# A change to a kernel

A Trainium2 kernel in raw Bass. Each change is traced through the code before it is run; then its result is given, and at the end why.

## The inputs

From the reference program:

~~~python
D_MODEL = 1024
BATCH = 1
SEQ = 512
DEPTH = 1
MIX_WIDTH = D_MODEL
A_HEADS = 4
A_DV = MIX_WIDTH // 2 // A_HEADS
A_DK = A_DV // 2
B_HEADS = 4
B_DV = MIX_WIDTH // 2 // B_HEADS
B_DK = B_DV // 2
A_QK = A_HEADS * A_DK
A_V = A_HEADS * A_DV
B_QK = B_HEADS * B_DK
B_V = B_HEADS * B_DV
GLA_RANK = 16
GLA_GATE_TEMP = 16.0
CONV_W = 3
D_FF = 2816
CHUNK = 64
EPS = 1e-6
IN_WIDTHS = (2 * A_QK, A_V, A_V, 4 * A_HEADS, B_QK, B_QK, B_V, B_V, 2 * GLA_RANK)
IN_COLS = 2 * A_QK + A_V + A_V + 4 * A_HEADS + B_QK + B_QK + B_V + B_V + 2 * GLA_RANK
DEPTH_2 = 2
N_EVEN = (DEPTH_2 + 1) // 2
N_ODD = DEPTH_2 // 2
MEM_LEN = 256
XA_HEADS = 4
XA_HEAD_DIM = D_MODEL // XA_HEADS
POOL_W = D_MODEL // 2
POOL_WINDOWS = (2, 4, 8, 16)
N_POOL_GROUPS = len(POOL_WINDOWS)
POOL_GROUP = POOL_W // N_POOL_GROUPS
CONV_W_2 = D_MODEL // 2
CONV_K = 31
MLA_HEADS = 16
QK_NOPE = 64
QK_ROPE = 32
V_HEAD = 64
Q_LORA = 384
KV_LORA = 256
ROPE_THETA = 10000.0
Q_BLOCK = 128
FFN_CONV_K = 3
NEG = -1e30
def setup_inputs(seed=0):
    out = dict(first_inputs(seed))
    for name, value in second_inputs(seed + 1).items():
        if name != "x":
            out[name + "_2"] = value
    return out
def setup_inputs(seed=0):
    import zlib
    import numpy as np
    out = dict(_drawn_inputs(seed))
    spreads = {}
    factors = {'mlstm_conv_b': 3.42,
     'gla_b': 8.0,
     'ffn_conv_b': 4.706,
     'norm_mix_g_2': 8.0,
     'norm_xa_g_2': 8.0,
     'norm_mem_g_2': 8.0,
     'norm_ffn_g_2': 8.0,
     'ffn_conv_b_2': 8.0,
     'pool_scale_2': 8.0,
     'conv_dw_b_2': 22.59,
     'conv_ln_g_2': 21.65,
     'conv_ln_b_2': 30.372,
     'mla_q_norm_g_2': 8.0,
     'mla_kv_norm_g_2': 8.0,
     'final_norm_g_2': 8.419}
    for name, (base, spread) in spreads.items():
        noise = np.random.default_rng([zlib.crc32(name.encode()), seed]).standard_normal(out[name].shape)
        drawn = base * np.exp(spread * noise) if base else spread * noise
        out[name] = __import__('jax').numpy.asarray(drawn.astype(out[name].dtype))
    for name, factor in factors.items():
        out[name] = (out[name] * factor).astype(out[name].dtype)
    return out
~~~

## The kernel

This version passes the check below. Parts that the changes do not touch are left out, as marked.

~~~python
import numpy as np
import concourse.bass as bass
from concourse import mybir
from contextlib import ExitStack
F32 = mybir.dt.float32
F32R = mybir.dt.float32r
I32 = mybir.dt.int32
ALU = mybir.AluOpType
ACT = mybir.ActivationFunctionType
AX = mybir.AxisListType
P = 128
S = 512
D = 1024
KD = D // P
NB = S // P
# ... lines 16 to 19 left out
RING = 4
UNIT = 1024
# ... lines 22 to 26 left out
MLA_HEADS = 16
# ... lines 28 to 39 left out
for _n, _w in VEC_SIZES:
# ... lines 41 to 46 left out
for _n, _w in CONST_SIZES:
# ... lines 48 to 50 left out
UNITS = [("lr_gates", 1, 8 * 48), ("a_qk", 4, 1024), ("b_qk", 4, 1024), ("a_v", 4, 1024), ("b_v", 4, 1024),
         ("a_o", 4, 1024), ("b_r", 4, 1024), ("w_out", 8, 1024)]
for _i in range(3):
# ... lines 54 to 64 left out
for _n, _c, _w in UNITS:
    UNIT0[_n] = _at
    _at += _c
NUNITS = _at
SEQ = []
for _n, _c, _w in UNITS:
    if _n == "pc_in":
        SEQ += [("mem_k0", _i) for _i in range(4)]
# ... lines 73 to 78 stand in the diff
MEMORY = [POS["mem_k0", _i] for _i in range(4, 8)]
MEMORY += [POS[_n, _i] for _n in ("mem_v0", "mem_k1", "mem_v1") for _i in range(8)]
TILES = [("col_sum1", 1), ("row_sum1", 1), ("gates", 1), ("lr", 1), ("a_qk", 4), ("cum", 1), ("b_qk", 4),
         ("log_a", 4), ("gate_rows", 2), ("a_v", 4), ("b_v", 4), ("a_o", 4), ("b_r", 4)]
OWN_BANKS = {}
for _n in range(9):
# ... lines 85 to 96 left out
for _i in range(3):
    if _i == 1:
        TILES += [("mem_k0a", (0,)), ("post1", 1), ("mem_k0a", (1,)), ("pc_in", (4, 8, 5)), ("row_sum3", 1),
                  ("pc_in", (9,)), ("conv", (0, 1)), ("pc_in", (6, 10, 7, 11, 0, 1, 2, 3)), ("conv", (2, 3)),
                  ("mem_k0b", 4), ("mem_v0", 4), ("mem_k1", 8), ("pool", (0, 1)), ("mem_v1", (0, 1)),
                  ("pool", (2, 3)), ("mem_v1", (2, 3)), ("ln_mean", 1), ("pc_out", 4), ("ln_var", 1),
                  ("pc_out", (4, 5, 6, 7))]
        OWN_BANKS.update({"post1": [0], "row_sum3": [3], "conv": [4, 5, 6, 7], "pool": [4, 5, 4, 5],
                          "pc_in": [3, 6, 7, 0, 0, 2, 7, 1, 1, 6, 0, 2], "mem_k0a": [4, 5], "mem_k0b": [1, 2, 3, 0],
# ... lines 106 to 113 stand in the diff
    TILES += [(f"row_sum_f{_i}", 1)]
    for _t, _c in enumerate(THIRDS):
        TILES += [(f"ff{_i}_gu{_t}", 2 * _c)]
        if (_i, _t) == (0, 0):
            TILES += [("ff0_d0", range(4)), ("mem_sums", 1), ("ff0_d0", range(4, 8))]
        else:
            TILES += [(f"ff{_i}_d{_t}", 8)]
TILES += [("row_sum_end", 1)]
TILES = [(_n, range(_c) if isinstance(_c, int) else _c) for _n, _c in TILES]
TILE0, _at = {}, 0
for _n, _ in TILES:
    if _n not in TILE0:
        TILE0[_n] = _at
        _at += sum(len(_c) for _m, _c in TILES if _m == _n)
BANK, TURN, TILE_DONE = [0] * _at, [0] * _at, [None] * _at
_next, _uses, _others = 0, [0] * 8, 0
_count = {n: k for n, k, _ in UNITS}
for _n, _i in [(_n, _i) for _n, _c in TILES for _i in _c]:
    _t = TILE0[_n] + _i
    BANK[_t] = OWN_BANKS[_n][_i] if _n in OWN_BANKS else _next % 8
# ... lines 134 to 136 left out
    if _n in ("gates", "lr"):
# ... lines 138 to 140 left out
    elif _n in ("a_v", "b_v", "q_pe"):
        TILE_DONE[_t] = ("unit", POS[_n, _count[_n] - 1] + 1)
    elif _n in ("mem_k0a", "mem_k0b"):
# ... lines 144 to 146 left out
    elif _n in _count:
# ... lines 148 to 154 left out
for _n in ("mix_pre", "post0", "ffn_pre", "mem", "post1", "mix2_0", "ln", "xa0", "ffn2_0", "mix2_1", "xa1", "ffn2_1",
           "final"):
# ... lines 157 to 162 left out
def mtile(kind, h, b):
    i = h + {"s": 0, "t": 1, "o": 2}[kind]
    start = (0, 4)[i] if i < 2 else 9 * i - 6 if i <= MLA_HEADS else 9 * MLA_HEADS - 1
    if kind == "t":
        start += (4 if i < MLA_HEADS else 0) + (1 if i >= 2 else 0)
    elif kind == "o":
        start += 4 if i < MLA_HEADS else 0
# ... lines 170 to 177 stand in the diff
        place = [1472]
        def at(name, shape, dt=F32, offset=None):
            size = int(np.prod(shape[1:])) * 4
            if offset is None:
                offset = place[0]
                place[0] += (size + 63) // 64 * 64
            return nc.alloc_sbuf_tensor_at(name, shape, dt, offset=offset)
# ... lines 185 to 188 left out
        hnH = at("hnH", [P, KD, S], F32R)
        hnL = at("hnL", [P, KD, S], F32R)
# ... lines 191 to 197 left out
        wH = at("wH", [P, RING, UNIT], F32R)
        wL = at("wL", [P, RING, UNIT], F32R)
# ... lines 200 to 205 left out
        rstd = at("rstd", [P, S])
        rcol = at("rcol", [P, NB])
        ssq = at("ssq", [P, S])
        sq = at("sq", [P, 2, S])
        lnb = at("lnb", [P, S])
        lncol = at("lncol", [P, NB])
        lnv = at("lnv", [P, S])
        tmpY = at("tmpY", [P, 1])
        scr = place[0]
        TOP = 229344
# ... lines 216 to 272 left out
        up2 = up + 4 * KB2
        rmem = at("rmem", [P, MEM], offset=up2)
        cosT = at("cosT", [P, NB, 16], offset=up2 + 1088)
        sinT = at("sinT", [P, NB, 16], offset=up2 + 1344)
        posI = at("posI", [P, NB], I32, offset=up2 + 1600)
        posF = at("posF", [P, NB], offset=up2 + 1664)
        angA = at("angA", [P, NB, 16], offset=up2 + 1728)
        angB = at("angB", [P, NB, 16], offset=up2 + 1984)
        angC = at("angC", [P, NB, 16], offset=up2 + 2240)
# ... lines 282 to 288 stand in the diff
        PADU = 16
        upad = at("upad", [P, 4, S + PADU], offset=scr)
        wina = at("wina", [P, S + PADU], offset=hn_at + 10 * KB2)
        winb = at("winb", [P, S + PADU], offset=hn_at + 12 * KB2)
        sigb = at("sigb", [P, 2, S], offset=scr + 17152)
        glp = at("glp", [P, 4, S + 32], offset=scr + 8448)
# ... lines 295 to 305 left out
        cH = at("cH", [P, 5, S], F32R, offset=scr)
        cL = at("cL", [P, 5, S], F32R, offset=scr + 5 * KB2)
        rq = at("rq", [P, S], offset=scr + 10 * KB2)
        QC = at("QC", [P, MLA_HEADS, S], offset=hn_at)
        KC = at("KC", [P, MLA_HEADS, S], offset=act_at)
        VL = at("VL", [P, NB, D], offset=mix_at)
        qpn = at("qpn", [P, 2, S], offset=up)
        qpr = at("qpr", [P, 2, S], offset=up + 2 * KB2)
# ... lines 314 to 318 left out
        def v(name, i=0):
            return VT[:, VEC[name] + i:VEC[name] + i + 1]
        def c(name, w=P):
            return CT[:, CONST[name]:CONST[name] + w]
        ident, ones, past, future = c("ident"), c("ones"), c("past"), c("future")
# ... lines 324 to 327 left out
        split = sem("split")
        unit_done = sem("unit_done")
        tile_done = sem("tile_done")
        evacuated = [sem(f"evacuated{i}") for i in range(8)]
# ... lines 332 to 337 left out
        rstd_ready = sem("rstd_ready")
# ... lines 339 to 341 left out
        def sig(name):
            if name not in named:
                named[name] = sem(name)
            return named[name]
        def tile_wait(eng, n):
            kind, count = TILE_DONE[n]
            eng.wait_ge(unit_done if kind == "unit" else tile_done, count)
        def gone_wait(eng, n):
            eng.wait_ge(evacuated[BANK[n]], TURN[n] + 1)
        def free(ins, n):
            ins.then_inc(evacuated[BANK[n]], 1)
        def psum(n):
            return bank[BANK[n]]
        NORM = {n: i for i, n in enumerate(NORMS)}
        WIDTH = {n: w for n, _, w in UNITS}
        COUNT = {n: k for n, k, _ in UNITS}
# ... lines 358 to 368 left out
        def _(sp):
            def load(u, slot, w):
                sp.dma_start(raw[:, slot, 0:w], weights[u, :, 0:w]).then_inc(loaded[slot], 16)
            for u0, n, w, kind, ahead in runs:
                i0 = 0
                while i0 < n and (u0 + i0 < RING or (n - i0) % RING):
                    if u0 + i0 >= RING:
                        sp.wait_ge(split, u0 + i0 - RING + 1)
# ... lines 377 to 381 left out
                if i0 < n:
                    with sp.Fori(0, (n - i0) // RING) as i:
                        for j in range(RING):
                            u = u0 + i0 + j
                            sp.wait_ge(split, i * RING + (u - RING + 1))
# ... lines 387 to 389 left out
        def _(pool):
# ... lines 391 to 394 left out
            def split_unit(u, slot, turn, w):
# ... lines 396 to 399 left out
                nc.gpsimd.tensor_tensor(wL[:, slot, 0:w], raw[:, slot, 0:w], wH[:, slot, 0:w].bitcast(F32),
                                        ALU.subtract).then_inc(split, 1)
            for u0, n, w, kind, _ in runs:
                i0 = 0
                if kind == "memory":
                    with pool.Fori(0, n // RING) as i:
                        for j in range(RING):
                            slot = (u0 + j) % RING
                            pool.wait_ge(sig("memory_hi"), i * RING + (j + 1))
                            nc.gpsimd.tensor_tensor(wL[:, slot, 0:w], raw[:, slot, 0:w],
                                                    wH[:, slot, 0:w].bitcast(F32), ALU.subtract).then_inc(split, 1)
                    skipped[0] += n
                    continue
                while i0 < n and (u0 + i0 < RING or (n - i0) % RING):
                    u = u0 + i0
                    if u >= RING:
                        pool.wait_ge(unit_done, u - RING + 1)
# ... lines 417 to 425 left out
        def _(pe):
            mm = nc.tensor.matmul
            def claim(n):
                if TURN[n] > 0:
                    pe.wait_ge(evacuated[BANK[n]], TURN[n])
            def three(out_, aH, aL, bH, bL, first, last):
                mm(out_, aH, bH, start=first, stop=False)
                mm(out_, aH, bL, start=False, stop=False)
                return mm(out_, aL, bH, start=False, stop=last)
            def wait_hn(norm, k):
                pe.wait_ge(hn_ready, KD * NORM[norm] + k + 1)
            def project(name, bH, bL, kd=KD, cols=S, ready=None, after={}, lead=0, order=None):
                order = range(COUNT[name]) if order is None else order
                def part(i, k):
                    u, n = POS[name, i], TILE0[name] + i
                    if k == 0:
                        pe.wait_ge(split, u + 1)
                        claim(n)
                    cut = slice(k * P, k * P + P)
                    last = three(psum(n)[:, 0:cols], wH[:, u % RING, cut], wL[:, u % RING, cut],
                                 bH[:, k, :], bL[:, k, :], k == 0, k == kd - 1)
                    if k == kd - 1:
                        last.then_inc(unit_done, 1)
                for k in range(kd if lead else 0):
                    ready(k)
                    for i in order[:lead]:
                        part(i, k)
                for at_, i in enumerate(order):
                    if at_ >= lead:
                        for k in range(kd):
                            part(i, k)
                    if at_ in after:
                        after[at_]()
            def project_natural(name, aH, aL, kd, blocks, tile0, u0, units, ready=None):
                for i in range(units):
                    u = u0 + i
                    pe.wait_ge(split, u + 1)
                    ks = [k for k in (2 * i, 2 * i + 1) if k < kd]
                    for b in range(blocks):
                        n = tile0 + b
                        if i == 0:
                            claim(n)
                        tok = slice(b * P, b * P + P)
                        for k in ks:
                            cut = slice((k - 2 * i) * S, (k - 2 * i) * S + S)
                            last = three(psum(n)[:, :], aH[:, k, tok], aL[:, k, tok], wH[:, u % RING, cut],
                                         wL[:, u % RING, cut], k == 0, k == kd - 1)
                    last.then_inc(unit_done, 1)
            def row_sums(n, norm, cols=S):
                pe.wait_ge(sq_used, SQ_END[norm])
                claim(n)
                mm(psum(n)[:, 0:cols], ones, ssq[:, 0:cols], start=True, stop=True).then_inc(tile_done, 1)
            def col_sums(n, norm, blocks=NB):
                pe.wait_ge(sq_used, SQ_END[norm])
                claim(n)
                for b in range(blocks):
                    last = mm(psum(n)[:, b:b + 1], ssq[:, b * P:b * P + P], ones[:, 0:1], start=True, stop=True)
                last.then_inc(tile_done, 1)
            def memory_key(i):
# ... lines 485 to 491 left out
                for k in range(KD):
                    cut = slice(k * P, k * P + P)
# ... lines 494 to 510 left out
            for k in range(KD):
                wait_hn("mix_pre", k)
                cut = slice(k * 48 + 16, k * 48 + 48)
# ... lines 514 to 517 left out
            for b in range(NB):
                for k in range(KD):
                    tok = slice(b * P, b * P + P)
                    cut = slice(k * 48, k * 48 + 16)
# ... lines 522 to 571 left out
            def weigh(i):
                h, d = i // 2, i % 2
                pe.wait_ge(sig("weights_m"), i + 1)
                for name in ("num", "den"):
                    n = TILE0[f"{name}{i}"]
                    claim(n)
                    for q, j in enumerate(range(NB) if d == 0 else range(NB - 1, -1, -1)):
                        cols = slice(j * P, S) if d == 0 else slice(0, j * P + P)
# ... lines 580 to 600 left out
            for cc in range(2):
                for lev in range(10):
                    if lev > 0:
                        pe.wait_ge(sig("level_qk"), cc * 9 + lev)
                    for hh in range(2):
# ... lines 606 to 608 left out
                        for half in range(2 if lev == 9 else 1):
# ... lines 610 to 620 left out
                            last.then_inc(tile_done, 1)
                for hh in range(2):
# ... lines 623 to 636 left out
                    last.then_inc(tile_done, 1)
            head_sums("norm_b", 1)
            project("w_out", actH, actL, ready=lambda k: pe.wait_ge(sig("y_ready"), k + 1), lead=3)
# ... lines 640 to 646 left out
            def cross_attention(l):
                norm = f"xa{l}"
                project(f"xq{l}", hnH, hnL, ready=lambda k: wait_hn(norm, k), lead=2,
                        after={1: lambda: row_sums(TILE0[f"row_sum_x{l}"], norm)})
                base = TILE0[f"xatt{l}"]
                def scores(h):
                    for pair in range(2):
# ... lines 654 to 656 left out
                        for q in range(2):
                            tok = slice((2 * pair + q) * P, (2 * pair + q) * P + P)
# ... lines 659 to 661 left out
                        last.then_inc(tile_done, 1)
                def turn(h):
                    for pair in range(2):
# ... lines 665 to 671 left out
                        last.then_inc(tile_done, 1)
                def values(h):
                    gone_wait(pe, xtile(base, "t", h, 1))
                    for f in range(2):
# ... lines 676 to 680 left out
                        last.then_inc(tile_done, 1)
# ... lines 682 to 689 left out
                project(f"xo{l}", actH, actL, ready=lambda k: gone_wait(pe, xtile(base, "o", k // 2, k % 2)), lead=2)
            project("pc_in", hnH, hnL, ready=lambda k: wait_hn("mix2_0", k), lead=3,
                    order=[4, 8, 5, 9, 6, 10, 7, 11, 0, 1, 2, 3],
                    after={3: lambda: row_sums(TILE0["row_sum3"], "mix2_0")})
            def pool_groups(gs):
                for g in gs:
# ... lines 696 to 698 left out
                    mm(psum(n)[:, :], pwt[:, g, :], pooled[:, g, :], start=True, stop=True).then_inc(tile_done, 1)
# ... lines 700 to 706 left out
            project("mem_k1", memH[1], memL[1], cols=MEM, ready=lambda k: wait_hn("mem1", k), lead=2)
# ... lines 708 to 714 left out
            mm(psum(n)[:, :], ones, ssq[:, :], start=True, stop=True).then_inc(tile_done, 1)
            def out_pairs(pairs, half, ks):
                for k in ks:
# ... lines 718 to 721 left out
                    for i in pairs:
                        u = POS["pc_out", 3 * half + i]
                        if k == 0:
                            pe.wait_ge(split, u + 1)
                        for q in range(2):
# ... lines 727 to 729 left out
                            cut = slice((4 * q + k) * P, (4 * q + k) * P + P)
# ... lines 731 to 733 left out
                        if k == 3:
                            last.then_inc(unit_done, 1)
# ... lines 736 to 741 left out
            for m in (6, 7):
                n, u = TILE0["pc_out"] + m, POS["pc_out", m]
                pe.wait_ge(split, u + 1)
                claim(n)
                for k in range(KD):
                    cut = slice(k * P, k * P + P)
                    last = three(psum(n)[:, :], wH[:, u % RING, cut], wL[:, u % RING, cut], actH[:, k, :],
                                 poolL[:, k, :] if k < 4 else actL[:, k, :], k == 0, k == KD - 1)
# ... lines 750 to 772 stand in the diff
                for b in range(NB):
# ... lines 774 to 820 stand in the diff
                    w = (b + 1) * P
                    mm(psum(n)[:, 0:w], QC[0:96, h, b * P:b * P + P], KC[0:96, h, 0:w], start=True, stop=False)
                    mm(psum(n)[:, b * P:w], identR[:, :], neg_futureR[:, :], start=False, stop=True).then_inc(tile_done, 1)
            def att_turn(h):
                for b in range(NB):
                    n = mtile("t", h, b)
                    claim(n)
                    pe.wait_ge(sig("m_probs"), 4 * h + b + 1)
                    for j in range(b + 1):
                        last = nc.tensor.transpose(psum(n)[:, j * P:j * P + P], EM[:, h % 2, b, j * P:j * P + P], ident)
                    last.then_inc(tile_done, 1)
            def att_values(h):
                n = mtile("o", h, 0)
# ... lines 834 to 839 stand in the diff
                              start=(j == 0), stop=(j == NB - 1))
                last.then_inc(tile_done, 1)
            pe.wait_ge(sig("mask_ready"), 2)
            for i in range(MLA_HEADS + 2):
                if i < MLA_HEADS:
# ... lines 845 to 850 left out
            project("mla_o", oH_, oL_, ready=lambda k: gone_wait(pe, mtile("o", 2 * k + 1, 0)), lead=2)
# ... lines 852 to 855 left out
        def _(act):
            step, nsq = [0], [0]
            run = nc.scalar.activation
            def link(ins):
                step[0] += 1
                ins.then_inc(a_step, 1)
                act.wait_ge(a_step, step[0])
            def square(src, cols=S, dst=None):
                if dst is None:
                    if nsq[0] >= 2:
                        act.wait_ge(sq_used, nsq[0] - 1)
                    dst = sq[:, nsq[0] % 2, 0:cols]
                run(dst, src, ACT.Square).then_inc(sq_ready, 1)
                nsq[0] += 1
            def high(dst, src, gain):
                run(dst, src, ACT.Copy, scale=gain).then_inc(hi_ready, 1)
# ... lines 872 to 874 left out
            def inverse_root(n, dst, tmp, width, cols=S, signal=None, rows=P):
                nc.scalar.preload_act_table_set("natural_log_exp_and_others")
                tile_wait(act, n)
                free(run(tmp, psum(n)[0:rows, 0:cols], ACT.Ln, bias=v("eps"), scale=1.0 / width), n)
                gone_wait(act, n)
                run(dst, tmp, ACT.Exp, scale=-0.5).then_inc(signal, 1)
# ... lines 881 to 886 left out
            def feed_forward(f):
                base = TILE0[f"row_sum_f{f}"]
                row_root(base)
                for t, chunks in enumerate(THIRDS):
                    for j in range(chunks):
# ... lines 892 to 896 left out
                        run(cva[:, s_, :], gpad[:, s_, mid:mid + S], ACT.Identity, bias=v(f"fconv_b{f}", q),
                            scale=v(f"fconv_w{f}", 3 * q + 1)).then_inc(sig("conv_mid"), 1)
# ... lines 899 to 901 left out
                        if j == 0 and t > 0:
                            act.wait_ge(unit_done, LAST[f"ff{f}_d{t - 1}"])
                        act.wait_ge(sig("hval_ready"), i + 1)
                        run(actH[:, j, :], hval[:, s_, :], ACT.Copy).then_inc(sig("hid_hi"), 1)
# ... lines 906 to 931 left out
            for i in range(4):
                gone_wait(act, TILE0["a_qk"] + i)
                run(cvm[:, i % 2, :], cpad[:, i % 2, 2:2 + S], ACT.Identity, bias=v("mconv_b", i),
                    scale=v("mconv_w", 3 * i + 1)).then_inc(sig("conv_mid"), 1)
# ... lines 936 to 1058 left out
            def memory_high(i):
                u = MEMORY[i]
                act.wait_ge(loaded[u % RING], 16 * (u // RING + 1))
                act.wait_ge(unit_done, u - RING + 1)
                run(wH[:, u % RING, :], raw[:, u % RING, :], ACT.Copy).then_inc(sig("memory_hi"), 1)
# ... lines 1064 to 1076 left out
            def pool_take(g):
                n = TILE0["pool"] + g
                tile_wait(act, n)
                run(actH[:, g, :], psum(n)[:, :], ACT.Copy, scale=v("pool_scale", g)).then_inc(sig("pool_hi"), 1)
            for i in (0, 2):
                memory_key(0, i)
            for c_ in range(4):
# ... lines 1084 to 1087 left out
                run(sigb[:, c_ % 2, :], psum(n)[:, :], ACT.Sigmoid).then_inc(evacuated[BANK[n]], 1)
# ... lines 1089 to 1092 left out
            for i in range(28):
# ... lines 1094 to 1101 left out
                if i == 8:
                    act.wait_ge(sig("conv31"), 2 * CONV_K)
                    act.wait_ge(unit_done, LAST["pc_in"])
# ... lines 1105 to 1120 left out
            act.wait_ge(unit_done, LAST["mem_v1"])
            for c_ in range(4):
                act.wait_ge(sig("scaled"), c_ + 1)
# ... lines 1124 to 1126 left out
                run(actH[:, 4 + c_, :], ybuf[:, c_ % 2, :], ACT.Copy).then_inc(sig("conv_hi"), 1)
# ... lines 1128 to 1168 left out
            feed_forward(1)
            for c_ in range(KD):
                gone_wait(act, TILE0["ff1_d2"] + c_)
                norm_chunk("mix2_1", c_)
            act.wait_ge(sig("angle"), 1)
            run(sinT[:, :, :], angB[:, :, :], ACT.Sin).then_inc(sig("turned"), 1)
# ... lines 1175 to 1199 stand in the diff
                if b >= 2:
                    act.wait_ge(sig("q_rotated"), b - 1)
# ... lines 1202 to 1226 stand in the diff
                    n = mtile("t", h, b)
                    tile_wait(act, n)
                    if h >= 2:
                        tile_wait(act, mtile("o", h - 2, 0))
                    free(run(PX2[:, h % 2, 0:b + 1, b * P:b * P + P],
                             psum(n)[:, 0:(b + 1) * P].rearrange("p (j q) -> p j q", q=P), ACT.Copy), n)
# ... lines 1233 to 1238 stand in the diff
                act.wait_ge(sig("m_max"), i + 1)
                for b in range(NB):
                    n = mtile("s", i, b)
                    if i >= 2:
                        tile_wait(act, mtile("t", i - 2, b))
                    w = (b + 1) * P
                    free(run(EM[:, i % 2, b, 0:w], psum(n)[:, 0:w], ACT.Exp, bias=mst[:, i % 2, 4 + b:5 + b], scale=scale,
# ... lines 1246 to 1266 left out
        def _(dve):
            step, nsq, nhn, nroot, nconv, posts = [0], [0], [0], [0], [0], [0]
            tt, ts, stt = nc.vector.tensor_tensor, nc.vector.tensor_scalar, nc.vector.scalar_tensor_tensor
            def link(ins):
                step[0] += 1
                ins.then_inc(v_step, 1)
                dve.wait_ge(v_step, step[0])
# ... lines 1274 to 1283 left out
            def low(dst, src, gain, hi):
                dve.wait_ge(hi_ready, nhn[0] + 1)
                stt(dst, src, gain, hi.bitcast(F32), ALU.mult, ALU.subtract).then_inc(hn_ready, 1)
# ... lines 1287 to 1291 left out
            def root_wait():
                nroot[0] += 1
                dve.wait_ge(rstd_ready, nroot[0])
            def scaled(dst, n, rows=slice(0, P)):
                tile_wait(dve, n)
                free(tt(dst, psum(n)[rows, :], rstd[rows, :], ALU.mult), n)
            def convolve(pad, acc, left, right, w, q):
# ... lines 1299 to 1301 left out
                stt(acc, pad[:, right:right + S], v(w, 3 * q + 2), acc, ALU.mult, ALU.add).then_inc(sig("conv_done"), 1)
# ... lines 1303 to 1316 left out
            def feed_forward(f, next_norm):
                root_wait()
# ... lines 1319 to 1351 left out
            def post_norm(gain, next_norm):
                root_wait()
                def scale(c_):
                    tt(MIX[:, c_, :], MIX[:, c_, :], rstd[:, :], ALU.mult).then_inc(sig("post_scaled"), 1)
# ... lines 1356 to 1446 left out
            for i in range(10):
                if i < 8:
# ... lines 1449 to 1451 left out
                    for j in range(NB):
                        cols = slice(j * P, S) if d == 0 else slice(0, j * P + P)
# ... lines 1454 to 1477 left out
            for cc in range(2):
# ... lines 1479 to 1500 left out
                def level_take(lev):
                    for hh in range(2):
                        n = TILE0[f"lev{cc}_{lev}"] + hh
                        tile_wait(dve, n)
                        src = psum(n)[:, :].rearrange("p (b t) -> p b t", b=NB)
# ... lines 1506 to 1550 left out
            def window(i):
# ... lines 1552 to 1557 left out
                if i <= g:
                    shift = 2 ** i
                    lo = 2 * shift - 1
                    src = sums(i)
# ... lines 1562 to 1570 left out
            def tap(c_, k):
# ... lines 1572 to 1574 left out
                if k == 0:
                    dve.wait_ge(evacuated[BANK[n]], TURN[n])
# ... lines 1577 to 1600 left out
            dve.wait_ge(unit_done, LAST["pc_in"])
            for k in range(CONV_K):
# ... lines 1603 to 1608 left out
                if k == 24:
                    for c_ in range(2):
                        gone_wait(dve, TILE0["conv"] + c_)
                    tt(ssq[:, :], cvb[:, 0, :], cvb[:, 1, :], ALU.add).then_inc(sig("ln_part"), 1)
# ... lines 1613 to 1615 left out
            tt(ssq[:, :], psum(TILE0["conv"] + 3)[:, :], ssq[:, :], ALU.add).then_inc(sig("ln_sum"), 1)
# ... lines 1617 to 1619 left out
            for c_ in range(4):
                n = TILE0["conv"] + c_
                if c_ < 2:
                    tt(cvb[:, c_, :], cvb[:, c_, :], meanb[:, :], ALU.subtract).then_inc(sig("centred"), 1)
# ... lines 1624 to 1627 left out
            root_wait()
            for c_ in range(4):
                tt(cvb[:, c_, :], cvb[:, c_, :], rstd[:, :], ALU.mult).then_inc(sig("scaled"), 1)
# ... lines 1631 to 1643 left out
            def cross_attention(l, next_norm):
                base = TILE0[f"xatt{l}"]
                root_wait()
# ... lines 1647 to 1677 left out
            link(ts(angB[:, :, :], angA[:, :, :], 1.0 / TWO_PI, ROUND, ALU.mult, ALU.add))
            link(ts(angB[:, :, :], angB[:, :, :], ROUND, None, ALU.subtract))
            for part in (TWO_PI_A, TWO_PI_B, TWO_PI_C):
                link(stt(angA[:, :, :], angB[:, :, :], -part, angA[:, :, :], ALU.mult, ALU.add))
            link(ts(angC[:, :, :], angA[:, :, :], TWO_PI / 4, TWO_PI / 2, ALU.add, ALU.is_gt))
            link(stt(angC[:, :, :], angC[:, :, :], -TWO_PI, angA[:, :, :], ALU.mult, ALU.add))
            link(ts(angC[:, :, :], angC[:, :, :], TWO_PI / 4, None, ALU.add))
# ... lines 1685 to 1757 stand in the diff
                n = mtile("o", h, 0)
                rows = slice(64 * (h % 2), 64 * (h % 2) + 64)
                free(tt(oHL[rows, h // 2 * 2 + 1, :], psum(n)[rows, :], oHL[rows, h // 2 * 2, :].bitcast(F32),
                        ALU.subtract), n)
            def att_rows(h):
                for b in (1, 3):
# ... lines 1764 to 1769 left out
            for i in range(MLA_HEADS):
# ... lines 1771 to 1776 left out
                ts(mst[:, s_, 4:8], mst[:, s_, 0:4], -scale, None, ALU.mult).then_inc(sig("m_max"), 1)
# ... lines 1778 to 1794 left out
            root_wait()
# ... lines 1796 to 1849 left out
        at = 0
# ... lines 1851 to 1860 left out
def lay_vectors(a):
    cols = {
# ... lines 1863 to 1925 left out
~~~

## The check

Each version is built for the chip and then run in the instruction-level simulator with its race detector on. The run must end, and the outputs must be finite and agree with the reference within bounds. A version can fail by a data race, a semaphore race, a deadlock, NaN or inf, wrong values, a read of memory that it has not written, or a refusal by the build. The simulator fills memory that was never written with NaN and refuses most reads of bytes that still belong to an earlier tile.

## Change 1, to the kernel above

~~~diff
--- before.py
+++ after.py
@@ -73,6 +73,12 @@
         SEQ += [("pc_in", 4 + _i // 2 + 4 * (_i % 2)) for _i in range(8)] + [("pc_in", _i) for _i in range(4)]
     elif _n == "mem_k0":
         SEQ += [("mem_k0", _i) for _i in range(4, 8)]
+    elif _n == "k_pe":
+        SEQ += [("w_dq", 3), ("w_dq", 4), ("k_pe", 0)] + [("w_dq", _i) for _i in range(3)]
+        SEQ += [("k_nope", _i) for _i in range(2)] + [("q_pe", _i) for _i in range(2)]
+        SEQ += [("q_nope", _i) for _i in range(4)]
+    elif _n in ("w_dq", "k_nope", "q_pe", "q_nope"):
+        continue
     else:
         SEQ += [(_n, _i) for _i in range(_c)]
 POS = {_key: _i for _i, _key in enumerate(SEQ)}
@@ -106,8 +112,10 @@
                           "mem_v0": [1, 2, 3, 0], "mem_k1": [1, 2, 3, 0] * 2, "mem_v1": [1, 2, 3, 0],
                           "ln_mean": [4], "ln_var": [5], "pc_out": [1, 2, 3, 0, 6, 7, 4, 5]})
     if _i == 2:
-        TILES += [("row_sum6", 1), ("col_sum6", 1), ("k_pe", 1), ("w_dq", 5), ("q_sum", 2), ("kv_sum", 2),
-                  ("q_nope", 8), ("q_pe", 4), ("k_nope", 8), ("k_turn", 1), ("q_turn01", 2), ("mla_v", 8), ("q_turn23", 2)]
+        TILES += [("w_dq", (3, 4)), ("k_pe", 1), ("w_dq", (0,)), ("row_sum6", 1), ("w_dq", (1,)), ("k_cols", 1),
+                  ("w_dq", (2,)), ("kv_sum", 2), ("k_nope", 8), ("q_sum", 2), ("q_pe", 4), ("k_turn", 1),
+                  ("q_nope", range(4)), ("q_turn", (0, 1)), ("q_nope", range(4, 8)), ("q_turn", (2,)),
+                  ("mla_v", range(4)), ("q_turn", (3,)), ("mla_v", range(4, 8))]
         TILES += [("att", 9 * MLA_HEADS), ("mla_o", 8)]
     if _i > 0:
         TILES += [(f"row_sum_x{_i - 1}", 1), (f"xq{_i - 1}", 8), (f"xatt{_i - 1}", 24), (f"xo{_i - 1}", 8)]
@@ -170,8 +178,6 @@
     return TILE0["att"] + start + b
 def key_tile(i):
     return TILE0["mem_k0a"] + i // 2 if i < 4 else TILE0["mem_k0b"] + i - 4
-def turn_tile(b):
-    return TILE0["q_turn01"] + b if b < 2 else TILE0["q_turn23"] + b - 2
 def program(nc, x_t, mem_t, positions, weights, pool_w, gla_w2, vecs, consts, masks, out):
     ctx = ExitStack()
     with ctx:
@@ -282,7 +288,9 @@
         rcq = at("rcq", [P, 8], offset=up2 + 2496)
         kpn = at("kpn", [P, NB, 32], offset=up2 + 2560)
         kpr = at("kpr", [P, NB, 32], offset=up2 + 3072)
-        assert up2 + 3584 + 2048 <= TOP, (up2, TOP)
+        kpT = at("kpT", [32, S], offset=up2 + 3584)
+        rkv = at("rkv", [P, S], offset=up2 + 5632)
+        assert up2 + 5632 + 2048 <= TOP, (up2, TOP)
         mem_at = (scr + 22528, act_at + 8 * KB2)
         memH = [at(f"memH{i}", [P, KD, MEM], F32R, offset=mem_at[i]) for i in range(2)]
         memL = [at(f"memL{i}", [P, KD, MEM], F32R, offset=mem_at[i] + 4 * KB2) for i in range(2)]
@@ -750,23 +758,36 @@
                 last.then_inc(unit_done, 1)
             cross_attention(0)
             feed_forward(1, "ffn2_0")
-            n, u = TILE0["k_pe"], POS["k_pe", 0]
-            pe.wait_ge(split, u + 1)
+            def latent(i, ks, cols=P):
+                name = "w_dq" if i < 5 else "k_pe"
+                u, n = (POS[name, i], TILE0[name] + i) if i < 5 else (POS[name, 0], TILE0[name])
+                for k in ks:
+                    if k == 0:
+                        pe.wait_ge(split, u + 1)
+                        claim(n)
+                    cut = slice(k * cols, k * cols + cols)
+                    last = three(psum(n)[0:cols, :], wH[:, u % RING, cut], wL[:, u % RING, cut], hnH[:, k, :],
+                                 hnL[:, k, :], k == 0, k == KD - 1)
+                if ks[-1] == KD - 1:
+                    last.then_inc(unit_done, 1)
+            for k in range(KD):
+                wait_hn("mix2_1", k)
+                latent(3, [k])
+                latent(4, [k])
+                latent(5, [k], 32)
+            latent(0, range(KD))
+            row_sums(TILE0["row_sum6"], "mix2_1")
+            latent(1, range(KD))
+            n = TILE0["k_cols"]
+            gone_wait(pe, TILE0["k_pe"])
             claim(n)
             for b in range(NB):
-                for k in range(KD):
-                    wait_hn("mix2_1", k)
-                    tok = slice(b * P, b * P + P)
-                    cut = slice(k * 32, k * 32 + 32)
-                    last = three(psum(n)[:, b * 32:b * 32 + 32], hnH[:, k, tok], hnL[:, k, tok], wH[:, u % RING, cut],
-                                 wL[:, u % RING, cut], k == 0, k == KD - 1)
-            last.then_inc(unit_done, 1)
-            row_sums(TILE0["row_sum6"], "mix2_1")
-            col_sums(TILE0["col_sum6"], "mix2_1")
-            project("w_dq", hnH, hnL)
-            for i, name in enumerate(("q_sum", "kv_sum")):
+                last = nc.tensor.transpose(psum(n)[:, b * 32:b * 32 + 32], kpT[:, b * P:b * P + P], ident[0:32, 0:32])
+            last.then_inc(tile_done, 1)
+            latent(2, range(KD))
+            def latent_sums(i, name, added):
                 n = TILE0[name]
-                pe.wait_ge(sig("lora_added"), (3, 5)[i])
+                pe.wait_ge(sig("lora_added"), added)
                 claim(n)
                 mm(psum(n)[:, :], ones, sq[:, i, :], start=True, stop=True).then_inc(tile_done, 1)
                 claim(n + 1)
@@ -774,47 +795,55 @@
                     last = mm(psum(n + 1)[:, b:b + 1], sq[:, i, b * P:b * P + P], ones[:, 0:1], start=True, stop=True)
                 last.then_inc(tile_done, 1)
             def turn_positions(b):
-                n = turn_tile(b)
+                n = TILE0["q_turn"] + b
                 pe.wait_ge(sig("q_rotated"), b + 1)
                 claim(n)
                 for g in range(4):
                     last = nc.tensor.transpose(psum(n)[:, g * P:g * P + P], qpr[:, b % 2, g * P:g * P + P], ident)
                 last.then_inc(tile_done, 1)
+            def contents(name, i, per, kd, c0):
+                u = POS[name, i]
+                pe.wait_ge(split, u + 1)
+                for q in range(per):
+                    n = TILE0[name] + per * i + q
+                    claim(n)
+                    for k in range(kd):
+                        cut = slice((q * kd + k) * P, (q * kd + k) * P + P)
+                        last = three(psum(n)[:, :], wH[:, u % RING, cut], wL[:, u % RING, cut],
+                                     cH[:, c0 + k, :], cL[:, c0 + k, :], k == 0, k == kd - 1)
+                last.then_inc(unit_done, 1)
+            latent_sums(1, "kv_sum", 2)
+            pe.wait_ge(sig("c_ready"), 2)
+            for i in range(2):
+                contents("k_nope", i, 4, 2, 3)
+            latent_sums(0, "q_sum", 5)
             pe.wait_ge(sig("c_ready"), 5)
-            for name, per, kd, c0 in (("q_nope", 2, 3, 0), ("q_pe", 0, 3, 0), ("k_nope", 4, 2, 3), ("mla_v", 0, 2, 3)):
-                if name == "q_pe":
-                    project_natural(name, cH, cL, kd, NB, TILE0[name], POS[name, 0], 2)
-                    continue
-                if name == "mla_v":
-                    n = TILE0["k_turn"]
-                    pe.wait_ge(sig("k_rotated"), 1)
-                    claim(n)
-                    for b in range(NB):
-                        last = nc.tensor.transpose(psum(n)[0:32, b * P:b * P + P], kpr[:, b, :], ident)
-                    last.then_inc(tile_done, 1)
-                    turn_positions(0)
-                    turn_positions(1)
-                    for g in range(2):
-                        project_natural(name, cH[:, c0:c0 + 2, :], cL[:, c0:c0 + 2, :], kd, NB, TILE0[name] + 4 * g,
-                                        POS[name, g], 1)
-                    continue
-                for i in range(COUNT[name]):
-                    u = POS[name, i]
-                    pe.wait_ge(split, u + 1)
-                    for q in range(per):
-                        n = TILE0[name] + per * i + q
-                        claim(n)
-                        for k in range(kd):
-                            cut = slice((q * kd + k) * P, (q * kd + k) * P + P)
-                            last = three(psum(n)[:, :], wH[:, u % RING, cut], wL[:, u % RING, cut],
-                                         cH[:, c0 + k, :], cL[:, c0 + k, :], k == 0, k == kd - 1)
-                    last.then_inc(unit_done, 1)
+            project_natural("q_pe", cH, cL, 3, NB, TILE0["q_pe"], POS["q_pe", 0], 2)
+            n = TILE0["k_turn"]
+            pe.wait_ge(sig("k_rotated"), 1)
+            claim(n)
+            for b in range(NB):
+                last = nc.tensor.transpose(psum(n)[0:32, b * P:b * P + P], kpr[:, b, :], ident)
+            last.then_inc(tile_done, 1)
+            for i in range(2):
+                contents("q_nope", i, 2, 3, 0)
+            turn_positions(0)
+            turn_positions(1)
+            for i in range(2, 4):
+                contents("q_nope", i, 2, 3, 0)
             turn_positions(2)
-            turn_positions(3)
-            gone_wait(pe, TILE0["mla_v"] + 7)
-            gone_wait(pe, turn_tile(2))
-            gone_wait(pe, turn_tile(3))
+            for g in range(2):
+                project_natural("mla_v", cH[:, 3:5, :], cL[:, 3:5, :], 2, NB, TILE0["mla_v"] + 4 * g,
+                                POS["mla_v", g], 1)
+                if g == 0:
+                    turn_positions(3)
+            for b in range(NB):
+                gone_wait(pe, TILE0["q_turn"] + b)
+            gone_wait(pe, TILE0["k_turn"])
             def att_scores(h):
+                gone_wait(pe, TILE0["q_nope"] + h // 2)
+                if h >= 4:
+                    pe.wait_ge(sig("k_copied"), 16 * 3)
                 for b in range(NB):
                     n = mtile("s", h, b)
                     claim(n)
@@ -834,6 +863,7 @@
                 claim(n)
                 for b in (0, 1, 2, 3):
                     gone_wait(pe, mtile("t", h, b))
+                gone_wait(pe, TILE0["mla_v"] + 7)
                 rows = slice(64 * (h % 2), 64 * (h % 2) + 64)
                 for j in range(NB):
                     last = mm(psum(n)[rows, j * P:], VL[:, j, h * 64:h * 64 + 64], PX2[:, h % 2, j, j * P:],
@@ -1175,25 +1205,22 @@
             act.wait_ge(sig("angle"), 2)
             run(cosT[:, :, :], angC[:, :, :], ACT.Sin).then_inc(sig("turned"), 1)
             row_root(TILE0["row_sum6"])
-            inverse_root(TILE0["col_sum6"], rcol[:, :], lncol[:, :], D, NB, sig("rcol_ready"))
-            act.wait_ge(sig("rcol_ready"), 2)
-            n = TILE0["k_pe"]
-            tile_wait(act, n)
-            for b in range(NB):
-                last = run(kpn[:, b, :], psum(n)[:, b * 32:b * 32 + 32], ACT.Copy, scale=rcol[:, b:b + 1])
-            free(last, n)
-            for i in range(5):
-                gone_wait(act, TILE0["w_dq"] + i)
+            for i, chunk in enumerate((3, 4, 0, 1, 2)):
+                gone_wait(act, TILE0["w_dq"] + chunk)
                 if i >= 2:
                     act.wait_ge(sig("lora_added"), i - 1)
                 run(qpr[:, i % 2, :], qpn[:, i % 2, :], ACT.Square).then_inc(sig("lora_sq"), 1)
-                run(cH[:, i, :], qpn[:, i % 2, :], ACT.Copy, scale=v("q_norm", i) if i < 3 else v("kv_norm", i - 3))\
-                    .then_inc(sig("c_hi"), 1)
-            inverse_root(TILE0["q_sum"], rq[:, :], lnb[:, :], 384, signal=sig("lora_root"))
+                gain = v("q_norm", chunk) if chunk < 3 else v("kv_norm", chunk - 3)
+                run(cH[:, chunk, :], qpn[:, i % 2, :], ACT.Copy, scale=gain).then_inc(sig("c_hi"), 1)
+                if i == 3:
+                    n = TILE0["k_cols"]
+                    tile_wait(act, n)
+                    free(run(kpn[:, :, :], psum(n)[:, 0:NB * 32].rearrange("p (b r) -> p b r", b=NB), ACT.Copy), n)
+            inverse_root(TILE0["kv_sum"], rkv[:, :], lnb[:, :], 256, signal=sig("kv_root"))
+            inverse_root(TILE0["kv_sum"] + 1, rcq[:, 4:8], lncol[:, :], 256, NB, sig("lora_root"))
+            inverse_root(TILE0["q_sum"], rq[:, :], lnb[:, :], 384, signal=sig("q_root"))
             inverse_root(TILE0["q_sum"] + 1, rcq[:, 0:4], lncol[:, :], 384, NB, sig("lora_root"))
-            inverse_root(TILE0["kv_sum"], rstd[:, :], lnb[:, :], 256, signal=rstd_ready)
-            inverse_root(TILE0["kv_sum"] + 1, rcq[:, 4:8], lncol[:, :], 256, NB, sig("lora_root"))
-            act.wait_ge(sig("lora_root"), 3)
+            act.wait_ge(sig("lora_root"), 2)
             for b in range(NB):
                 n = TILE0["q_pe"] + b
                 tile_wait(act, n)
@@ -1202,25 +1229,30 @@
                 else:
                     act.wait_ge(sig("c_ready"), 5)
                 free(run(qpn[:, b % 2, :], psum(n)[:, :], ACT.Copy, scale=rcq[:, b:b + 1]), n)
+                if b == 1:
+                    n = TILE0["k_turn"]
+                    tile_wait(act, n)
+                    free(run(KC[64:96, 0:4, :], psum(n)[0:32, :].unsqueeze(1).broadcast_to([32, 4, S]), ACT.Copy), n)
+                    gone_wait(act, n)
+                    for g in range(1, 4):
+                        act.dma_start(KC[64:96, 4 * g:4 * g + 4, :], KC[64:96, 0:4, :]).then_inc(sig("k_copied"), 16)
             def position_rows(b):
-                n = turn_tile(b)
+                n = TILE0["q_turn"] + b
                 tile_wait(act, n)
                 for j in range(4):
                     last = run(QC[64:96, j:MLA_HEADS:4, b * P:b * P + P],
                                psum(n)[32 * j:32 * j + 32, :].rearrange("p (g t) -> p g t", g=4), ACT.Copy)
                 free(last, n)
-            n = TILE0["k_turn"]
-            tile_wait(act, n)
-            run(KC[64:96, 8:16, :], psum(n)[0:32, :].unsqueeze(1).broadcast_to([32, 8, S]), ACT.Copy)\
-                .then_inc(sig("k_rows"), 1)
-            for b in range(2):
+            def latent_values(g):
+                for b in range(NB):
+                    n = TILE0["mla_v"] + 4 * g + b
+                    tile_wait(act, n)
+                    free(run(VL[:, b, g * S:g * S + S], psum(n)[:, :], ACT.Copy, scale=rcq[:, 4 + b:5 + b]), n)
+            for b in range(3):
                 position_rows(b)
-            for i in range(8):
-                n = TILE0["mla_v"] + i
-                tile_wait(act, n)
-                b = i % 4
-                free(run(VL[:, b, (i // 4) * S:(i // 4) * S + S], psum(n)[:, :], ACT.Copy, scale=rcq[:, 4 + b:5 + b]), n)
-            position_rows(2)
+            latent_values(0)
+            position_rows(3)
+            latent_values(1)
             scale = (64 + 32) ** -0.5
             def att_rows(h):
                 for b in (0, 2):
@@ -1233,6 +1265,8 @@
             def att_high(h):
                 n = mtile("o", h, 0)
                 tile_wait(act, n)
+                if h == 0:
+                    act.wait_ge(sig("k_copied"), 16 * 3)
                 rows = slice(64 * (h % 2), 64 * (h % 2) + 64)
                 run(oHL[rows, h // 2 * 2, :], psum(n)[rows, :], ACT.Copy).then_inc(sig("m_hi"), 1)
             for i in range(MLA_HEADS):
@@ -1685,73 +1719,75 @@
             ts(angB[:, :, :], angA[:, :, :], 3.1415925, -3.1415925, ALU.min, ALU.max).then_inc(sig("angle"), 1)
             ts(angC[:, :, :], angC[:, :, :], 3.1415925, -3.1415925, ALU.min, ALU.max).then_inc(sig("angle"), 1)
             root_wait()
-            for i in range(5):
-                g_ = v("q_norm", i) if i < 3 else v("kv_norm", i - 3)
-                n = TILE0["w_dq"] + i
-                scaled(qpn[:, i % 2, :], n)
+            def latent_in(i):
+                n = TILE0["w_dq"] + (3, 4, 0, 1, 2)[i]
+                tile_wait(dve, n)
+                free(tt(qpn[:, i % 2, :], psum(n)[:, :], rstd[:, :], ALU.mult), n)
                 gone_wait(dve, n)
+            def latent_split(i):
+                chunk = (3, 4, 0, 1, 2)[i]
+                g_ = v("q_norm", chunk) if chunk < 3 else v("kv_norm", chunk - 3)
                 dve.wait_ge(sig("lora_sq"), i + 1)
-                dst, src = sq[:, i // 3, :], qpr[:, i % 2, :]
-                if i in (0, 3):
+                dst, src = sq[:, chunk // 3, :], qpr[:, i % 2, :]
+                if chunk in (0, 3):
                     ins = nc.vector.tensor_copy(dst, src)
                 else:
                     ins = tt(dst, dst, src, ALU.add)
                 ins.then_inc(sig("lora_added"), 1)
                 dve.wait_ge(sig("lora_added"), i + 1)
                 dve.wait_ge(sig("c_hi"), i + 1)
-                stt(cL[:, i, :], qpn[:, i % 2, :], g_, cH[:, i, :].bitcast(F32), ALU.mult, ALU.subtract)\
+                stt(cL[:, chunk, :], qpn[:, i % 2, :], g_, cH[:, chunk, :].bitcast(F32), ALU.mult, ALU.subtract)\
                     .then_inc(sig("c_ready"), 1)
-            def contents(name, dst, root):
-                for i in range(8):
-                    n = TILE0[name] + i
-                    tile_wait(dve, n)
-                    tt(dst[0:64, 2 * i, :], psum(n)[0:64, :], root[0:64, :], ALU.mult)
-                    free(tt(dst[0:64, 2 * i + 1, :], psum(n)[64:P, :], root[64:P, :], ALU.mult), n)
-            dve.wait_ge(sig("lora_root"), 1)
-            contents("q_nope", QC, rq)
+            latent_in(0)
+            latent_in(1)
+            scaled(kpT[:, :], TILE0["k_pe"], slice(0, 32))
+            for i in range(5):
+                latent_split(i)
+                if i < 3:
+                    dve.wait_ge(sig("c_ready"), i + 1)
+                    latent_in(i + 2)
+            def contents(name, i, dst, root):
+                n = TILE0[name] + i
+                tile_wait(dve, n)
+                tt(dst[0:64, 2 * i, :], psum(n)[0:64, :], root[0:64, :], ALU.mult)
+                free(tt(dst[0:64, 2 * i + 1, :], psum(n)[64:P, :], root[64:P, :], ALU.mult), n)
             def rotate(dst, src, b, heads):
-                w = [P, heads, 16]
-                cos, sin = cosT[:, b:b + 1, :].broadcast_to(w), sinT[:, b:b + 1, :].broadcast_to(w)
+                w = [P, src.shape[1], 16]
+                cos, sin = cosT[:, b, :], sinT[:, b, :]
+                if heads:
+                    cos, sin = cos.broadcast_to(w), sin.broadcast_to(w)
                 x1, x2 = src[:, :, 0:16], src[:, :, 16:32]
+                m = 16 * w[1]
                 t = [z.rearrange("p (h c) -> p h c", c=16) for z in
-                     (ssq[:, 0:16 * heads], ssq[:, 256:256 + 16 * heads], lnv[:, 0:16 * heads],
-                      lnv[:, 256:256 + 16 * heads])]
+                     (ssq[:, 0:m], ssq[:, 256:256 + m], lnv[:, 0:m], lnv[:, 256:256 + m])]
                 tt(t[0], x1, cos, ALU.mult)
                 tt(t[1], x2, sin, ALU.mult)
                 tt(t[2], x1, sin, ALU.mult)
                 link(tt(t[3], x2, cos, ALU.mult))
                 tt(dst[:, :, 0:16], t[0], t[1], ALU.subtract)
                 return tt(dst[:, :, 16:32], t[2], t[3], ALU.add)
+            def rotate_query(b):
+                gone_wait(dve, TILE0["q_pe"] + b)
+                if b >= 2:
+                    tile_wait(dve, TILE0["q_turn"] + b - 2)
+                rotate(qpr[:, b % 2, :].rearrange("p (h c) -> p h c", c=32),
+                       qpn[:, b % 2, :].rearrange("p (h c) -> p h c", c=32), slice(b, b + 1), True)\
+                    .then_inc(sig("q_rotated"), 1)
+                dve.wait_ge(sig("q_rotated"), b + 1)
+            dve.wait_ge(sig("kv_root"), 1)
+            for i in range(8):
+                contents("k_nope", i, KC, rkv)
             dve.wait_ge(sig("turned"), 2)
-            gone_wait(dve, TILE0["k_pe"])
-            for b in range(NB):
-                last = rotate(kpr[:, b:b + 1, :], kpn[:, b:b + 1, :], b, 1)
-                if b < NB - 1:
-                    link(last)
-            last.then_inc(sig("k_rotated"), 1)
+            gone_wait(dve, TILE0["k_cols"])
+            rotate(kpr[:, :, :], kpn[:, :, :], slice(0, NB), False).then_inc(sig("k_rotated"), 1)
             dve.wait_ge(sig("k_rotated"), 1)
-            for b in range(NB):
-                gone_wait(dve, TILE0["q_pe"] + b)
-                if b == 2:
-                    root_wait()
-                    contents("k_nope", KC, rstd)
-                if b >= 2:
-                    tile_wait(dve, turn_tile(b - 2))
-                if b == 3:
-                    n = TILE0["k_turn"]
-                    tile_wait(dve, n)
-                    dve.wait_ge(sig("k_rows"), 1)
-                    free(nc.vector.tensor_copy(KC[64:96, 0:8, :],
-                                               psum(n)[0:32, :].unsqueeze(1).broadcast_to([32, 8, S])), n)
-                rotate(qpr[:, b % 2, :].rearrange("p (h c) -> p h c", c=32),
-                       qpn[:, b % 2, :].rearrange("p (h c) -> p h c", c=32), b, MLA_HEADS).then_inc(sig("q_rotated"), 1)
-                dve.wait_ge(sig("q_rotated"), b + 1)
-            n = turn_tile(3)
-            tile_wait(dve, n)
-            for j in range(4):
-                last = nc.vector.tensor_copy(QC[64:96, j:MLA_HEADS:4, 3 * P:S],
-                                             psum(n)[32 * j:32 * j + 32, :].rearrange("p (g t) -> p g t", g=4))
-            free(last, n)
+            rotate_query(0)
+            rotate_query(1)
+            dve.wait_ge(sig("q_root"), 1)
+            for i in range(8):
+                contents("q_nope", i, QC, rq)
+                if i in (3, 5):
+                    rotate_query(2 + i // 5)
             scale = (64 + 32) ** -0.5
             def att_low(h):
                 dve.wait_ge(sig("m_hi"), h + 1)
~~~

### Trace

1. The hunks in order.
- SEQ: from `k_pe` on the unit order becomes w_dq 3, 4, k_pe, w_dq 0-2, k_nope, q_pe, q_nope.
- TILES: the MLA tile order changes, `col_sum6` goes, `k_cols` comes, and `q_turn` becomes one name. `turn_tile` goes.
- Buffers: `kpT` at up2+3584 and `rkv` at up2+5632 are added, with a new assert.
- PE: `latent` interleaves three groups and transposes `kpT`. K contents come before Q, and the waits ahead of attention are spread.
- PE `att_values`: a wait on `mla_v`+7 moves here.
- ACT: chunk order, roots, the `KC` rows and three DMAs on `k_copied`, `latent_values`, and a wait in `att_high`.
- DVE: `latent_in`/`latent_split`, `kpT`, K contents, one K rotation, then Q contents with rotations 2 and 3 inside.

2. Do the unit counters still match? PE finishes units in the order w_dq3, w_dq4, k_pe (all at k=7), w_dq0, 1, 2, k_nope0-1, q_pe0-1, q_nope0-3, mla_v. SEQ has the same order, so POS+1 is the right `unit_done` value. Three units are open at once and RING is 4. The lines forming `runs` and packing the host weights are left out; `weights[u]` is addressed by u, and earlier names are already permuted in SEQ.

3. Does `tile_done` match? PE increments for row_sum6, k_cols, kv_sum x2, q_sum x2, k_turn, q_turn 0, 1, 2, 3. TILES, with unit-counted names dropped, lists exactly these. The total is 45 tiles before and 45 after, so attention starts on the same relative bank.

4. Relative banks, first tile as 0: w_dq3=0, w_dq4=1, k_pe=2, w_dq0=3, row_sum6=4, w_dq1=5, k_cols=6, w_dq2=7, kv_sum=0,1, k_nope=2..7,0,1, q_sum=2,3, q_pe=4..7, k_turn=0, q_nope0-3=1..4, q_turn0-1=5,6, q_nope4-7=7,0,1,2, q_turn2=3, mla_v0-3=4..7, q_turn3=0, mla_v4-7=1..4. The three interleaved groups lie in three banks, so no `first_mm` clears another's bits, by the Trainium skill's PSUM page.

5. Can the start lock? DVE takes w_dq3, w_dq4 and k_pe after `root_wait`; row_sum6 needs only w_dq0 issued before it. PE then waits for k_pe's evacuation, which DVE does before any split. Split 0 needs `lora_sq` 1 and `c_hi` 1, and ACT gives both once w_dq3 is evacuated. `latent_in(2)` follows split 0, `latent_in(4)` follows split 2. ACT at i=3 waits `lora_added` 2, increments both its semaphores, then waits for k_cols. PE reaches k_cols without needing that trip. This closes.

6. Are `qpn` and `qpr` overwritten early? `latent_in(2)` reuses slot 0 after `c_hi` 1 and `c_ready` 1. At i=4 slot 0 follows `c_hi` 3 and `c_ready` 3. ACT's square at i=2 waits `lora_added` 1, and at i=4 waits 3. The sums: chunk 3 copies to `sq[:, 1]` and chunk 4 adds, two increments, matching kv_sum's wait for 2. Chunk 0 copies at i=2, chunks 1 and 2 add, matching 5. `c_ready` 2 covers chunks 3 and 4 of cL, and DVE's `c_hi` waits cover cH.

7. Can the middle lock? kv_sum is freed by ACT after its loop. k_nope's last two tiles claim those banks. DVE scales K after `kv_root`, which comes from the first kv_sum tile alone. q_sum claims banks 2, 3, the first k_nope tiles. q_pe and k_turn claim banks DVE frees in its K contents. DVE then rotates K with k_cols freed in ACT's i=3 trip, so `k_rotated` comes. ACT copies q_pe 0 and 1, then waits for k_turn, which PE issues straight after q_pe. DVE needs q_pe 0 and 1 for rotations 0 and 1. No cycle appears.

8. The last part: DVE takes q_nope 0-3, then `rotate_query(2)` waits for q_turn0, issued after q_nope 0-3 with claims on 5 (q_pe1) and 6 (q_pe2). ACT frees q_pe2 on `q_rotated` 1. At i=5, `2 + i // 5` is 3; it needs q_turn1, already issued. q_nope4 claims bank 7, q_pe3, freed on `q_rotated` 2. q_turn2 claims 3 (q_nope2). q_turn3 claims 0 (q_nope5), freed before `rotate_query(3)`. mla_v6 claims 3, freed by `position_rows(2)`; mla_v7 claims 4, freed in `latent_values(0)`. ACT order agrees.

9. Shapes. `latent(5, [k], 32)` writes [32, 512] from 32 weight columns, the old packing with operands swapped. `scaled` multiplies by `rstd[0:32]`, so dropping `rcol` in the `kpn` copy is consistent. The transposes give [128, 32] each, four side by side. K rotation has w=[P,4,16], m=64; Q has [P,16,16], m=256, ending at column 512. `link` before the subtract covers the temporaries, and each rotation ends with a wait.

10. Root counters: one `rstd_ready` increment and one `root_wait` both go. `lora_root` gets two increments, both from ACT, and the wait is 2. `rkv` and `rq` have their own semaphores.

11. The `KC` DMAs. ACT writes `KC[64:96, 0:4, :]`, waits with `gone_wait(act, n)`, and then issues three DMAs into heads 4-15. They share a semaphore, but every wait asks for 48, the full total, so the early-fill case warned of on the Trainium skill's DMA page cannot occur. Heads 0-3 read rows after k_turn's evacuation; h>=4 waits 48. DVE writes only rows 0:64. The source is not rewritten. ACT's wait at h=0 orders later reuse of this memory.

12. Attention waits. `att_scores(h)` waits for q_nope h//2; DVE did all K contents before any Q contents. All q_turn evacuations are waited for before scores. QC overlays hn, whose last reader w_dq2 precedes `q_root`. `VL` is first read in `att_values`, after `mla_v`+7, ACT's last write. Scores may now run beside ACT's `latent_values(1)`, which reads `rcq`; the place of `mst` is left out. EM is written by ACT later, after its wait on `m_max`, and PX2 only after ACT's exponentials.

13. Space and overlap: the end moves from up2+5632 to up2+7680, by 2048 bytes, and an assert guards it. `up2` and TOP's slack cannot be formed from printed lines. Writes to `kpT` and `rkv` follow `root_wait`, past the feed-forward.

14. Forecast: no fault is established. The riskiest new access is the DMA fill of `KC` for heads 4-15, closed by `pe.wait_ge(sig("k_copied"), 16 * 3)`. What remains is the unseen layout and packing lines.

Verdict before the run: it passes the check (chance of passing: 84 in 100).

### Result

The version passed the check. It also gave the right result on a Trainium2 chip.

## Why change 1 passed

A near version failed with a data race:

~~~text
RaceCondition: Single-core race (core 0)
WRITE(oHL_160) without proper synchronization with prior op READ(KC_156) that updates k_copied to 48, but this WRITE only waited on k_copied >= 0. The prior op is SDMA packets on HWDGE queue of Activation (qActDynamicHW) engines 0,1,2,3,4,5,6,7,8,9,10,11,12,13,14,15 (#9 on engine 0).
Prior Instruction I-12933 : ACT DMACopy out=[dt.float32@KC_156_set+530432:[[8192, 32], [1, 2048]]] in=[dt.float32@KC_156_set+524288:[[8192, 32], [1, 2048]]] queue=qActDynamicHW mode=Copy oob_is_err=True cce_op=AluOpType.bypass single_packet=False ant_dge_precooked=False  update:S[k_copied]+=16
[cut]
~~~

From that version to this one:

~~~diff
--- before.py
+++ after.py
@@ -1207,5 +1207,5 @@
             row_root(TILE0["row_sum6"])
             for i, chunk in enumerate((3, 4, 0, 1, 2)):
-                act.wait_ge(sig("lora_in"), i + 1)
+                gone_wait(act, TILE0["w_dq"] + chunk)
                 if i >= 2:
                     act.wait_ge(sig("lora_added"), i - 1)
@@ -1266,4 +1266,6 @@
                 n = mtile("o", h, 0)
                 tile_wait(act, n)
+                if h == 0:
+                    act.wait_ge(sig("k_copied"), 16 * 3)
                 rows = slice(64 * (h % 2), 64 * (h % 2) + 64)
                 run(oHL[rows, h // 2 * 2, :], psum(n)[rows, :], ACT.Copy).then_inc(sig("m_hi"), 1)
@@ -1721,7 +1723,6 @@
                 n = TILE0["w_dq"] + (3, 4, 0, 1, 2)[i]
                 tile_wait(dve, n)
-                tt(qpn[:, i % 2, :], psum(n)[:, :], rstd[:, :], ALU.mult).then_inc(evacuated[BANK[n]], 1)
+                free(tt(qpn[:, i % 2, :], psum(n)[:, :], rstd[:, :], ALU.mult), n)
                 gone_wait(dve, n)
-                nc.vector.memset(tmpY[:, :], 0.0).then_inc(sig("lora_in"), 1)
             def latent_split(i):
                 chunk = (3, 4, 0, 1, 2)[i]
~~~

The easiest break is the key-row copy. ACT fills `KC[64:96, 0:4, :]` and then issues three `act.dma_start` transfers that read this block for heads 4 to 15. `gone_wait(act, n)` covers only the fill before them. PE waits for 48 on `k_copied` from `att_scores` with `h >= 4`, which protects the readers of the copies but does not hold ACT at `att_high` for h = 0 and h = 1, whose `att_values` PE issues earlier.

The near version's message names a `WRITE(oHL_160)` against the DMA's `READ(KC_156)`, with `k_copied` waited only to 0. So `oHL` takes over the bytes of `KC`; its declaration is left out. The printed source offset, 524288 = 64 × 8192, is head 0 at partition 64, and the destination is 6144 elements on: head 12, the third copy. The write's own id is cut. Likely it is the `att_high` copy for h = 1, whose rows 64 to 127 cover the source rows.

In this version `act.wait_ge(sig("k_copied"), 16 * 3)` at h = 0 stands on ACT before that copy and every later one. DVE's `oHL` writes follow through `m_hi`. The rule is in the Trainium skill's DMA page: only the full completion count shows that the data has landed; here that is 3 × 16 = 48. The near diff's `lora_in` lines do not touch this pair.

The trace in hindsight. Step 11 decided it: it saw that "ACT's wait at h=0 orders later reuse of this memory". One sentence there is false: "The source is not rewritten." The message shows `oHL` written over bytes the `KC` copy reads; the wait makes that rewrite late, not absent. Step 14 named only the PE wait as closing the copy, which leaves ACT's `oHL` write for h = 1 uncovered. The 45 tiles, the relative banks, the counter order and the growth of 2048 bytes recount correctly. The pass settles for this run the left-out `runs` and weight packing of step 2, the `mst` placement of step 12 and the space assert of step 13.

To carry over. When an on-chip copy moves to a DMA, check its source as well as its destination: each engine that later writes the source bytes, under any overlaid name, needs the copy's completion ordered before it, as here by the full semaphore count, even if the readers already wait.
